# Rework of the w_out staging and the decay prefix sum in prepare: four staging slots, rounding shared between the vector and scalar engines, prefix sum in two halves

A Trainium2 kernel in raw Bass, reviewed for correctness before it was run.

## The reference

~~~python
import math
import jax, jax.numpy as jnp
from jax import lax
import numpy as np
D_MODEL = 1024
BATCH = 1
SEQ = 2048
DEPTH = 1
N_MEM = 256
GLA_HEADS = 4
GLA_DK = D_MODEL // 16
GLA_DV = D_MODEL // 8
GLA_RANK = 16
GLA_GATE_NORM = 16.0
GLA_CHUNK = 64
SB_HEADS = 4
SB_DH = D_MODEL // 16
SB_BLOCK = 128
SB_GROUPS = 8
MEM_HEADS = 4
MEM_DH = D_MODEL // 16
GLA_QK_W = GLA_HEADS * GLA_DK
GLA_V_W = GLA_HEADS * GLA_DV
SB_W = SB_HEADS * SB_DH
MEM_W = MEM_HEADS * MEM_DH
D_MIX = GLA_V_W + SB_W + MEM_W
SPLIT_NAMES = ("gla_q", "gla_k", "gla_v", "gla_gate", "gla_alpha",
               "sb_q", "sb_k", "sb_v", "sb_gate", "mem_q", "mem_gate")
SPLIT_SIZES = (GLA_QK_W, GLA_QK_W, GLA_V_W, GLA_V_W, GLA_RANK,
               SB_W, SB_W, SB_W, SB_W, MEM_W, MEM_W)
D_IN = 3088
ALPHA = (2.0 * DEPTH) ** 0.25
BETA = (8.0 * DEPTH) ** -0.25
LN_EPS = 1e-5
RMS_EPS = 1e-6
kernel_name = "gla_stickbreaking_memxattn_deepnorm_hybrid"
def _split_cols(proj):
    parts, off = [], 0
    for n in SPLIT_SIZES:
        parts.append(proj[..., off:off + n])
        off += n
    return parts
def _layer_norm(x, g, b):
    xf = x.astype(jnp.float32)
    mu = jnp.mean(xf, axis=-1, keepdims=True)
    var = jnp.mean(jnp.square(xf - mu), axis=-1, keepdims=True)
    return ((xf - mu) * lax.rsqrt(var + LN_EPS) * g + b).astype(x.dtype)
def _gla(q, k, v, log_a):
    B, T, H, dk = q.shape
    dv = v.shape[-1]
    n = T // GLA_CHUNK
    def to_chunks(t):
        return t.astype(jnp.float32).reshape(B, n, GLA_CHUNK, H, t.shape[-1]).transpose(1, 0, 3, 2, 4)
    qc = to_chunks(q) * (dk ** -0.5)
    kc, vc, gc = to_chunks(k), to_chunks(v), to_chunks(log_a)
    causal = jnp.asarray(np.tril(np.ones((GLA_CHUNK, GLA_CHUNK), dtype=bool)))
    def step(S, inp):
        qb, kb, vb, gb = inp
        G = jnp.cumsum(gb, axis=2)
        o_inter = jnp.einsum('bhck,bhkv->bhcv', qb * jnp.exp(G), S)
        diff = G[:, :, :, None, :] - G[:, :, None, :, :]
        decay = jnp.exp(jnp.where(causal[None, None, :, :, None], diff, -jnp.inf))
        A = jnp.einsum('bhik,bhjk,bhijk->bhij', qb, kb, decay)
        o_intra = jnp.einsum('bhij,bhjv->bhiv', A, vb)
        G_last = G[:, :, -1]
        k_dec = kb * jnp.exp(G_last[:, :, None, :] - G)
        S = jnp.exp(G_last)[..., None] * S + jnp.einsum('bhck,bhcv->bhkv', k_dec, vb)
        return S, o_inter + o_intra
    S0 = jnp.zeros((B, H, dk, dv), jnp.float32)
    _, o = lax.scan(step, S0, (qc, kc, vc, gc))
    return o.transpose(1, 0, 3, 2, 4).reshape(B, T, H, dv)
def _stick_breaking(q, k, v):
    B, T, H, d = q.shape
    nq = T // SB_BLOCK
    n_groups = math.gcd(nq, SB_GROUPS)
    gs = nq // n_groups
    qf = (q.astype(jnp.float32) * (d ** -0.5)).transpose(0, 2, 1, 3)
    kt = k.astype(jnp.float32).transpose(0, 2, 1, 3)
    vt = v.astype(jnp.float32).transpose(0, 2, 1, 3)
    tri_in = jnp.asarray(np.tril(np.ones((SB_BLOCK, SB_BLOCK), np.float32), -1))
    outs = []
    for g in range(n_groups):
        nb = (g + 1) * gs
        L = nb * SB_BLOCK
        k_g, v_g = kt[:, :, :L], vt[:, :, :L]
        tri_blk = jnp.asarray(np.tril(np.ones((nb, nb), np.float32), -1))
        key_pos = jnp.arange(L)
        q_g = qf[:, :, g * gs * SB_BLOCK:(g + 1) * gs * SB_BLOCK].reshape(
            B, H, gs, SB_BLOCK, d).transpose(2, 0, 1, 3, 4)
        starts = (g * gs + jnp.arange(gs, dtype=jnp.int32)) * SB_BLOCK
        def block(args, k_g=k_g, v_g=v_g, tri_blk=tri_blk, key_pos=key_pos, nb=nb, L=L):
            qblk, start = args
            z = jnp.einsum('bhqd,bhkd->bhqk', qblk, k_g)
            q_pos = start + jnp.arange(SB_BLOCK)
            mask = key_pos[None, :] < q_pos[:, None]
            lsn = jax.nn.log_sigmoid(-z)
            lf = jnp.where(mask, lsn, 0.0).reshape(B, H, SB_BLOCK, nb, SB_BLOCK)
            within = jnp.einsum('bhqnk,kj->bhqnj', lf, tri_in)
            across = jnp.einsum('bhqn,nm->bhqm', jnp.sum(lf, axis=-1), tri_blk)
            rest = (within + across[..., None]).reshape(B, H, SB_BLOCK, L)
            w = jnp.exp(jnp.where(mask, z + lsn + rest, -jnp.inf))
            return jnp.einsum('bhqk,bhkd->bhqd', w, v_g)
        o = lax.map(block, (q_g, starts))
        outs.append(o.transpose(1, 2, 0, 3, 4).reshape(B, H, gs * SB_BLOCK, d))
    o = jnp.concatenate(outs, axis=2)
    return o.transpose(0, 2, 1, 3).reshape(B, T, H * d)
def _mem_attn(q, mem, w_mkv):
    B, T, _ = q.shape
    kv = mem @ w_mkv
    km = kv[..., :MEM_W].reshape(B, N_MEM, MEM_HEADS, MEM_DH)
    vm = kv[..., MEM_W:].reshape(B, N_MEM, MEM_HEADS, MEM_DH)
    qh = q.reshape(B, T, MEM_HEADS, MEM_DH)
    s = jnp.einsum('bthd,bmhd->bhtm', qh, km).astype(jnp.float32) * (MEM_DH ** -0.5)
    p = jax.nn.softmax(s, axis=-1)
    o = jnp.einsum('bhtm,bmhd->bthd', p, vm.astype(jnp.float32))
    return o.reshape(B, T, MEM_W)
def _layer(x, mem, w_in, w_a2, b_a, gla_nw, w_mkv, w_out, ln_g, ln_b):
    B, T, _ = x.shape
    proj = x @ w_in
    gq, gk, gv, gg, ga, sq, sk, sv, sg, mq, mg = _split_cols(proj)
    log_a = jax.nn.log_sigmoid((ga @ w_a2 + b_a).astype(jnp.float32)) / GLA_GATE_NORM
    o_gla = _gla(gq.reshape(B, T, GLA_HEADS, GLA_DK), gk.reshape(B, T, GLA_HEADS, GLA_DK),
                 gv.reshape(B, T, GLA_HEADS, GLA_DV), log_a.reshape(B, T, GLA_HEADS, GLA_DK))
    o_gla = o_gla * lax.rsqrt(jnp.mean(jnp.square(o_gla), axis=-1, keepdims=True) + RMS_EPS) * gla_nw
    o_gla = o_gla.reshape(B, T, GLA_V_W)
    o_sb = _stick_breaking(sq.reshape(B, T, SB_HEADS, SB_DH), sk.reshape(B, T, SB_HEADS, SB_DH),
                           sv.reshape(B, T, SB_HEADS, SB_DH))
    o_mem = _mem_attn(mq, mem, w_mkv)
    mix = jnp.concatenate([o_gla * jax.nn.silu(gg.astype(jnp.float32)),
                           o_sb * jax.nn.silu(sg.astype(jnp.float32)),
                           o_mem * jax.nn.silu(mg.astype(jnp.float32))], axis=-1).astype(x.dtype)
    y = mix @ w_out
    return _layer_norm(ALPHA * x + y, ln_g, ln_b)
def setup_inputs(seed: int = 0) -> dict:
    key = jax.random.key(seed)
    ks = jax.random.split(key, 10)
    x = jax.random.normal(ks[0], (BATCH, SEQ, D_MODEL), jnp.float32)
    mem = jax.random.normal(ks[1], (BATCH, N_MEM, D_MODEL), jnp.float32)
    col_scale = np.full((D_IN,), D_MODEL ** -0.5, np.float32)
    off = 0
    for name, n in zip(SPLIT_NAMES, SPLIT_SIZES):
        if name in ("gla_v", "sb_v"):
            col_scale[off:off + n] *= BETA
        off += n
    w_in = jax.random.normal(ks[2], (DEPTH, D_MODEL, D_IN), jnp.float32) * jnp.asarray(col_scale)
    w_alpha2 = jax.random.normal(ks[3], (DEPTH, GLA_RANK, GLA_QK_W), jnp.float32) * GLA_RANK ** -0.5
    b_alpha = 0.1 * jax.random.normal(ks[4], (DEPTH, GLA_QK_W), jnp.float32)
    gla_norm_w = 1.0 + 0.02 * jax.random.normal(ks[5], (DEPTH, GLA_DV), jnp.float32)
    mkv_scale = np.concatenate([np.full((MEM_W,), D_MODEL ** -0.5, np.float32),
                                np.full((MEM_W,), D_MODEL ** -0.5 * BETA, np.float32)])
    w_mem_kv = jax.random.normal(ks[6], (DEPTH, D_MODEL, 2 * MEM_W), jnp.float32) * jnp.asarray(mkv_scale)
    w_out = jax.random.normal(ks[7], (DEPTH, D_MIX, D_MODEL), jnp.float32) * (D_MIX ** -0.5 * BETA)
    ln_g = 1.0 + 0.02 * jax.random.normal(ks[8], (DEPTH, D_MODEL), jnp.float32)
    ln_b = 0.02 * jax.random.normal(ks[9], (DEPTH, D_MODEL), jnp.float32)
    return {"x": x, "mem": mem, "w_in": w_in, "w_alpha2": w_alpha2, "b_alpha": b_alpha,
            "gla_norm_w": gla_norm_w, "w_mem_kv": w_mem_kv, "w_out": w_out,
            "ln_g": ln_g, "ln_b": ln_b}
def reference(x, mem, w_in, w_alpha2, b_alpha, gla_norm_w, w_mem_kv, w_out, ln_g, ln_b):
    for l in range(DEPTH):
        x = _layer(x, mem, w_in[l], w_alpha2[l], b_alpha[l], gla_norm_w[l], w_mem_kv[l],
                   w_out[l], ln_g[l], ln_b[l])
    return x
_drawn_inputs = setup_inputs
def setup_inputs(seed=0):
    import zlib
    import numpy as np
    out = dict(_drawn_inputs(seed))
    spreads = {}
    factors = {'mem': 6.657,
     'b_alpha': 6.255,
     'gla_norm_w': 43.02,
     'w_mem_kv': 5.744,
     'ln_g': 8.984,
     'ln_b': 8.555}
    for name, (base, spread) in spreads.items():
        noise = np.random.default_rng([zlib.crc32(name.encode()), seed]).standard_normal(out[name].shape)
        drawn = base * np.exp(spread * noise) if base else spread * noise
        out[name] = __import__('jax').numpy.asarray(drawn.astype(out[name].dtype))
    for name, factor in factors.items():
        out[name] = (out[name] * factor).astype(out[name].dtype)
    return out
~~~

## The kernel before

This version passed the check below.

Parts that the change does not touch are left out, as marked.

~~~python
import concourse.bass as bass
from concourse import mybir
from concourse.alu_op_type import AluOpType as ALU
from contextlib import ExitStack
F32 = mybir.dt.float32
F32R = mybir.dt.float32r
I32 = mybir.dt.int32
ACT = mybir.ActivationFunctionType
AX = mybir.AxisListType
ds = bass.ds
P = 128
T = 2048
D = 1024
KC = D // P
NT = T // P
BANK = 512
N_MEM = 256
GLA_H, DK, DV, RANK = 4, 64, 128, 16
SB_H, DH = 4, 64
MEM_H = 4
SCALE = DH ** -0.5
ALPHA = 2.0 ** 0.25
LN_EPS, RMS_EPS = 1e-5, 1e-6
GQ, GK, GV, GG, GA = 0, 256, 512, 1024, 1536
SQ, SK, SV, SG, MQ, MG = 1552, 1808, 2064, 2320, 2576, 2832
D_IN = 3088
HW = SB_H * DH
SIGMOID_SET, EXP_LN_SET = 2, 6
FIRST_COLS = [SQ, SQ + P, SK, SK + P, GV, GV + P, GV + 2 * P, GV + 3 * P, SV, SV + P]
GATES = [SG, SG + P, MG, MG + P]
REST_COLS = [c for h in range(SB_H) for c in (GQ + h * P, GG + h * P, GATES[h])] + [MQ, MQ + P, GA]
def make_identity(nc, ident):
    with ExitStack() as ctx:
        zeroed = ctx.enter_context(nc.semaphore("ident_zeroed"))
        made = ctx.enter_context(nc.semaphore("ident_made"))
# ... lines 36 to 43 left out
UNIT = 3 * KC
# ... lines 45 to 49 left out
def turn_x(nc, x, w_in, cols, w_raw, w_first, w_next, x_hi, x_lo, qk_hi, qk_lo, ident):
    XS, US = 4, 4
    PAIR = 2 * P
    with ExitStack() as ctx:
        sb = lambda n, s, d=F32: ctx.enter_context(nc.sbuf_tensor(n, s, d))
        sem = lambda n: ctx.enter_context(nc.semaphore(n))
# ... lines 56 to 58 left out
        xt = ctx.enter_context(nc.psum_tensor("xt", [P, 2, D], F32))
        qa = ctx.enter_context(nc.psum_tensor("qa", [P, US, BANK], F32))
# ... lines 61 to 86 left out
        def _(sp):
# ... lines 88 to 91 left out
            for s in range(2):
                sp.dma_start(w_raw[s][:, :, :], w_columns(w_in, cols[s])).then_inc(w_loaded[s], 16)
            load_x(2)
            load_x(3)
# ... lines 96 to 105 left out
            for s in range(2):
                sp.dma_start(w_raw[s][:, :, :], w_columns(w_in, cols[2 + s])).then_inc(w_loaded[s], 16)
            for s in range(2, XS):
                reload(NT // XS - 2, s)
# ... lines 110 to 128 left out
        def _(act):
            for s in range(2):
                act.sem_inc(q_stored[s], 32)
            def tile(t, s, n):
# ... lines 133 to 135 left out
                if isinstance(t, int) and t == 1:
                    for g in range(2):
                        act.wait_ge(w_loaded[g], 16)
                        nc.scalar.activation(w_first[0][:, g], w_raw[g][:, :, :], ACT.Copy).then_inc(w_rounded, 1)
            def pair(j, parity):
                act.wait_ge(q_stored[parity], (j - parity) * 16 + 32)
# ... lines 142 to 153 left out
        def _(pool):
            for g in range(2):
                pool.wait_ge(w_loaded[g], 32)
                nc.gpsimd.tensor_copy(w_next[0][:, g], w_raw[g][:, :, :]).then_inc(next_rounded, 1)
        @block.vector
        def _(dve):
# ... lines 160 to 179 left out
def project_first(nc, w_in, cols, w_raw, w_pairs, x_hi, x_lo, qk_hi, qk_lo, v_nat, v_hi, v_lo):
    K_ROUNDS, V_ROUNDS = 1, 2
    ROUNDS = K_ROUNDS + V_ROUNDS + 1
    NU, NC = 8, T // BANK
    assert len(cols) == 2 * ROUNDS + 2
    SB_V = (K_ROUNDS + V_ROUNDS) * NU
    in_parts = list(range(K_ROUNDS * NU)) + list(range(SB_V, SB_V + NU))
    with ExitStack() as ctx:
        sb = lambda n, s, d=F32: ctx.enter_context(nc.sbuf_tensor(n, s, d))
        sem = lambda n: ctx.enter_context(nc.semaphore(n))
# ... lines 190 to 192 left out
        acc = ctx.enter_context(nc.psum_tensor("acc", [P, NU, BANK], F32))
# ... lines 194 to 203 left out
        def _(sp):
            for g in range(2, len(cols)):
                if g >= 4:
                    sp.wait_ge(w_split, g - 3)
                sp.dma_start(w_raw[g % 2][:, :, :], w_columns(w_in, cols[g])).then_inc(w_loaded[g % 2], 16)
        @block.gpsimd
        def _(pool):
            for g in range(2, len(cols)):
                r = g // 2
                pool.wait_ge(w_loaded[g % 2], r * 16)
                if r >= 2:
                    pool.wait_ge(acc_ready, (r - 1) * NU)
                nc.gpsimd.tensor_copy(w_pairs[r % 2][0][:, g % 2], w_raw[g % 2][:, :, :]).then_inc(w_rounded, 1)
        @block.tensor
        def _(pe):
# ... lines 219 to 293 left out
def stick_and_project(nc, w_in, cols, w_raw, w, x_hi, x_lo, qk_hi, qk_lo, v_hi, v_lo, projT, mq_hi, mq_lo, sbT, ident):
    PIECE = BANK
# ... lines 296 to 302 left out
    NP = len(pieces)
    last_piece = {p[0]: n for n, p in enumerate(pieces)}
    first_piece = {p[0]: n for n, p in reversed(list(enumerate(pieces)))}
    NC = T // BANK
    PER_HEAD = 3
    NU = PER_HEAD * NC
    TAIL = len(cols) - SB_H * PER_HEAD
    AB = 3
    OPENING = 3 * UNIT
    BESIDE = NP - 2
# ... lines 313 to 316 left out
    OT = 2
    assert NP % 4 == 0 and (2 * NU) % AB == 0 and NU % 2 == 0 and OPENING <= NC * UNIT
    LOADS = 6 * 16
    def is_gate(u):
        return u // NC > 0
    with ExitStack() as ctx:
        sb = lambda n, s, d=F32: ctx.enter_context(nc.sbuf_tensor(n, s, d))
        sem = lambda n: ctx.enter_context(nc.semaphore(n))
# ... lines 325 to 335 left out
        acc = ctx.enter_context(nc.psum_tensor("unit_acc", [P, AB, BANK], F32))
        zs = ctx.enter_context(nc.psum_tensor("zs", [P, 2, PIECE], F32))
        tb = ctx.enter_context(nc.psum_tensor("tb", [P, 2, BANK], F32))
        ob = ctx.enter_context(nc.psum_tensor("ob", [P, 2, P], F32))
# ... lines 340 to 362 left out
        mq_lo_stored = [sem(f"mq_lo_stored{s}") for s in range(2)]
        mq_units = [u for u in range(len(cols) * NC) if cols[u // NC] in (MQ, MQ + P)]
        assert mq_units[0] >= SB_H * NU and mq_units[0] % 2 == 0
        mq_lo_out = beta
# ... lines 367 to 374 left out
        def _(sp):
            def load_qk(h):
                k, q = slice(HW + h * DH, HW + (h + 1) * DH), slice(h * DH, (h + 1) * DH)
                if h:
                    sp.wait_ge(z_ready, h * NP)
                for part, cols_ in enumerate((slice(0, PIECE), slice(PIECE, T))):
                    for half in range(2):
                        rows = slice(half * DH, (half + 1) * DH)
                        for sb_, dram in ((k_hi, qk_hi[k]), (k_lo, qk_lo[k]), (q_both, (qk_hi, qk_lo)[half][q])):
                            sp.dma_start(sb_[rows, cols_].bitcast(F32), dram[:, cols_]).then_inc(qk_loaded[part], 16)
            def load_v(h):
# ... lines 386 to 390 left out
            def load_weights(g):
                if g < len(cols):
                    sp.wait_ge(w_split, g)
                    sp.dma_start(w_raw[:, :, :], w_columns(w_in, cols[g])).then_inc(w_loaded, 16)
            def store_unit(u):
                g, c = u // NC, u % NC
                rows = 2 * RANK if cols[g] == GA else P
                sp.wait_ge(evacuated, AB + u + 1)
                if u in mq_units:
                    row = cols[g] - MQ
                    sp.dma_start(mq_hi[row:row + P, c * BANK:(c + 1) * BANK], staged[:, u % 2, :]).then_inc(stored[u % 2], 16)
                    sp.dma_start(mq_lo[row:row + P, c * BANK:(c + 1) * BANK], mq_lo_out[:, u % 2, :]
                                 ).then_inc(mq_lo_stored[u % 2], 16)
                    return load_weights(g + 2) if c == 0 else None
                sp.dma_start(projT[cols[g]:cols[g] + rows, c * BANK:(c + 1) * BANK], staged[0:rows, u % 2, :]
                             ).then_inc(stored[u % 2], 16)
                if c == 0:
# ... lines 408 to 419 left out
            for h in range(SB_H):
                events = [(unit_step[u], 1, u) for u in range(NU)] + [(last_piece[i] + 1, 0, i) for i in range(OT - 1, NT, OT)]
                for step, is_unit, n in sorted(events):
# ... lines 423 to 426 left out
                    else:
                        if n == NT - 1 and h < SB_H - 1:
                            load_v(h + 1)
                        store_out(h, n)
            for u in range(SB_H * NU, len(cols) * NC):
                store_unit(u)
            for s in range(2):
                sp.wait_ge(stored[s], 16 + len(cols) * NC // 2 * 16)
                sp.wait_ge(out_stored[s], 32 + SB_H * NT // OT // 2 * 32)
                sp.wait_ge(mq_lo_stored[s], len(mq_units) // 2 * 16)
# ... lines 437 to 451 left out
        def _(act):
# ... lines 453 to 455 left out
            def head(h, parity):
# ... lines 457 to 476 left out
                def round_weights(u):
                    g = parity * PER_HEAD + u // NC + 2
                    act.wait_ge(w_loaded, (h - parity) * (PER_HEAD * 16) + (g - 1) * 16)
                    act.wait_ge(acc_ready, h * NU + (u + 1 + AB))
                    nc.scalar.activation(w[0][:, g % 2], w_raw[:, :, :], ACT.Copy).then_inc(w_rounded, 1)
                sigmoids(0)
                sigmoids(1)
# ... lines 484 to 491 left out
            heads(act, head)
            for u in range(SB_H * NU, len(cols) * NC):
                if u in mq_units:
                    act.wait_ge(acc_ready, u + 1 + AB)
                    act.wait_ge(stored[u % 2], (u // 2 + 1) * 16)
                    nc.scalar.activation(staged[:, u % 2, :].bitcast(F32R), acc[:, u % AB, :], ACT.Copy).then_inc(mq_rounded, 1)
                if u == (SB_H * PER_HEAD + 1) * NC - 1:
                    act.wait_ge(w_loaded, (len(cols) - 2) * 16)
                    act.wait_ge(acc_ready, u + 1 + AB)
                    nc.scalar.activation(w[0][:, 0, :, 0:RANK], w_raw[:, :, 0:RANK], ACT.Copy).then_inc(w_rounded, 1)
        @block.vector
        def _(dve):
# ... lines 504 to 510 left out
            def head(h, parity):
                def weights(p):
# ... lines 513 to 523 left out
                    nc.vector.tensor_tensor_scan(prod[:, p % 2, 0:n][:, ::-1], k, k, initial,
                                                 ALU.mult, ALU.bypass).then_inc(scanned, 1)
                    dve.wait_ge(scanned, h * NP + (p + 1))
                    nc.vector.tensor_tensor(prod[:, p % 2, 1:n + 1], beta[:, p % 2, 0:n],
                                            prod[:, p % 2, 1:n + 1], ALU.mult).then_inc(w_done, 1)
                def evacuate(u):
                    bank, out = acc[:, (parity * NU + u) % AB, :], staged[:, u % 2, :]
                    if is_gate(u):
                        dve.wait_ge(gate_sig, h * (NU - NC) + (u - NC + 1))
                        nc.vector.tensor_tensor(out, out, bank, ALU.mult).then_inc(evacuated, 1)
                    else:
                        dve.wait_ge(acc_ready, h * NU + (u + 1 + AB))
                        dve.wait_ge(stored[u % 2], h * (NU // 2 * 16) + (u // 2 * 16 + 16))
                        nc.vector.tensor_copy(out, bank).then_inc(evacuated, 1)
                def split_weights(u):
                    s = slot(parity, u)
                    dve.wait_ge(w_rounded, h * PER_HEAD + (u // NC + 1))
                    nc.vector.tensor_tensor(w[1][:, s], w_raw[:, :, :], w[0][:, s].bitcast(F32),
                                            ALU.subtract).then_inc(w_split, 1)
                def finish(i):
# ... lines 544 to 549 left out
                    nc.vector.tensor_tensor(out_sb[:, s, i % OT, :], out_sb[:, s, i % OT, :], ob[:, 1, :],
                                            ALU.add).then_inc(o_done, 1)
                for u in units_at(-1):
                    evacuate(u)
# ... lines 554 to 570 left out
            heads(dve, head)
            for u in range(SB_H * NU, len(cols) * NC):
                if u in mq_units:
                    n = u - mq_units[0]
# ... lines 575 to 583 left out
                if u == (SB_H * PER_HEAD + 1) * NC - 1:
                    dve.wait_ge(w_rounded, SB_H * PER_HEAD + 1)
                    nc.vector.tensor_tensor(w[0][:, 0, :, RANK:2 * RANK], w_raw[:, :, 0:RANK], w[0][:, 0, :, 0:RANK].bitcast(F32),
                                            ALU.subtract).then_inc(w_split, 1)
        @block.tensor
        def _(pe):
# ... lines 590 to 636 left out
                scores(1)
                pe.wait_ge(v_loaded, h * 32 + 32)
                for p in range(NP):
                    if p + 2 < NP:
                        scores(p + 2)
                    products(h, parity, products_before(p), products_before(p + 1))
                    transpose(p)
                    if p:
                        product(p - 1)
                product(NP - 1)
            heads(pe, head)
            products(0, 0, SB_H * NU * UNIT, (len(cols) - 1) * NC * UNIT)
            pe.wait_ge(w_split, len(cols))
            for c in range(NC):
                u = (len(cols) - 1) * NC + c
                pe.wait_ge(evacuated, u + 1)
                for k in range(KC):
                    for xp in (x_hi, x_lo):
                        last = nc.tensor.matmul(acc[:, u % AB, :], w[0][:, 0, k, :], xp[:, k, c * BANK:(c + 1) * BANK],
                                                start=(k == 0 and xp is x_hi), stop=(k == KC - 1 and xp is x_lo))
                last.then_inc(acc_ready, 1)
LEVELS = [64, 32, 16, 8, 4, 2, 1]
NL = len(LEVELS)
PAIRS = GLA_H // 2
W = PAIRS * P
MB = N_MEM // P
def prepare(nc, projT, mem, w_kv, w_alpha2, b_alpha, w_out, gsum, qk, fac, km_hi, km_lo, vm, w_hi, w_lo, level_mask, eye, ident):
    LA_C = BANK
    NLA = T // LA_C
    NL_OUT = PAIRS * NLA
    RS = 3
    with ExitStack() as ctx:
        sb = lambda n, s, d=F32: ctx.enter_context(nc.sbuf_tensor(n, s, d))
        sem = lambda n: ctx.enter_context(nc.semaphore(n))
        low = sb("low", [2 * RANK, T])
        w2 = sb("w2", [2 * RANK, GLA_H * DK])
        b2 = sb("b2", [P, PAIRS])
        logit = sb("logit", [P, PAIRS, T])
        soft = sb("soft", [P, PAIRS, T])
        within = sb("within", [P, T])
        mem_in = sb("mem_in", [P, MB, D])
        memT = sb("memT", [P, KC, N_MEM])
        w_sb = sb("w_sb", [P, 2, KC, HW])
        w_raw = sb("wo_raw", [P, RS, D])
        ps = ctx.enter_context(nc.psum_tensor("pre_ps", [P, 8, BANK], F32))
        low_loaded, mem_loaded = sem("low_loaded"), sem("mem_loaded")
        wkv_loaded = [sem(f"wkv_loaded{n}") for n in range(2)]
        wo_loaded = [sem(f"wo_loaded{s}") for s in range(RS)]
        wo_rounded, wo_split = sem("wo_rounded"), sem("wo_split")
        logit_ready, logit_out = sem("logit_ready"), sem("logit_out")
        soft_step, log_done, dve_step, pool_step = sem("soft_step"), sem("log_done"), sem("pre_dve"), sem("pre_pool")
        summed, first_g, first_diffs, first_abs = sem("summed"), sem("first_g"), sem("first_diffs"), sem("first_abs")
        memT_ps, memT_done, kv_ps = sem("memT_ps"), sem("memT_done"), sem("kv_ps")
        km_done, km_copied, first_qk_loaded = sem("km_done"), sem("km_copied"), sem("first_qk_loaded")
        block = ctx.enter_context(nc.Block())
        @block.sync
        def _(sp):
            sp.dma_start(low[:, :], projT[GA:GA + 2 * RANK, :]).then_inc(low_loaded, 16)
            for part in range(2):
                sp.dma_start(w2[part * RANK:(part + 1) * RANK, :], w_alpha2[0]).then_inc(low_loaded, 16)
            with nc.allow_non_contiguous_dma(reason="256 biases, once"):
                sp.dma_start(b2[:, :], b_alpha[0].rearrange("(a p) -> p a", p=P)).then_inc(low_loaded, 16)
            sp.dma_start(mem_in[:, :, :], mem[0].rearrange("(b p) d -> p b d", p=P)).then_inc(mem_loaded, 16)
            def load_w_out(k):
                if k >= RS:
                    sp.wait_ge(wo_split, k - RS + 1)
                sp.dma_start(w_raw[:, k % RS], w_out[0, k * P:(k + 1) * P, :]).then_inc(wo_loaded[k % RS], 16)
            for n in range(2):
                sp.dma_start(w_sb[:, n], w_kv[0].rearrange("(k p) c -> p k c", p=P)[:, :, n * HW:(n + 1) * HW]
                             ).then_inc(wkv_loaded[n], 16)
                load_w_out(n)
            for k in range(2, KC):
                load_w_out(k)
            load_keys_queries(sp, projT, qk, 0, 0, first_qk_loaded)
            sp.wait_ge(km_done, 4)
            for km in (km_hi, km_lo):
                for half in range(2):
                    rows, other = slice(half * DH, (half + 1) * DH), slice((1 - half) * DH, (2 - half) * DH)
                    sp.dma_start(km[other, half::2, :].bitcast(F32), km[rows, half::2, :].bitcast(F32)).then_inc(km_copied, 16)
            sp.wait_ge(km_copied, 64)
            sp.wait_ge(first_qk_loaded, 32)
        @block.gpsimd
        def _(pool):
            nc.gpsimd.memset(level_mask[:, :, :], 1.0).then_inc(pool_step, 1)
            pool.wait_ge(pool_step, 1)
            for l, c in enumerate(LEVELS):
                for n, (base, sign) in enumerate(((0, 1), (c - 1, -1))):
                    view = level_mask[:, l, :].rearrange("p (h b r) -> p h b r", h=GLA_H, r=c)
                    nc.gpsimd.affine_select(out=view, in_=view, compare_op=ALU.is_ge, fill=0.0, base=base,
                                            pattern=[[0, GLA_H], [-2 * c * sign, P // (2 * c)], [0, c]],
                                            channel_multiplier=sign).then_inc(pool_step, 1)
                    pool.wait_ge(pool_step, 2 + 2 * l + n)
            pool.wait_ge(first_g, 1)
            subtract_references(nc, fac).then_inc(first_diffs, 1)
        @block.tensor
        def _(pe):
            pe.wait_ge(low_loaded, 64)
            for n in range(NL_OUT):
                a, c = n // NLA, n % NLA
                if n >= 2:
                    pe.wait_ge(logit_out, n - 1)
                nc.tensor.matmul(ps[:, n % 2, :], w2[:, a * P:(a + 1) * P], low[:, c * LA_C:(c + 1) * LA_C],
# ... lines 739 to 745 left out
            pe.wait_ge(memT_done, MB)
            pe.wait_ge(wkv_loaded[0], 16)
            for a in range(2):
                for k in range(KC):
                    last = nc.tensor.matmul(ps[:, 6 + a, 0:N_MEM], w_sb[:, 0, k, a * P:(a + 1) * P], memT[:, k, :],
                                            start=(k == 0), stop=(k == KC - 1))
            last.then_inc(kv_ps, 1)
            pe.wait_ge(wkv_loaded[1], 16)
            for b in range(MB):
                for k in range(KC):
                    last = nc.tensor.matmul(ps[:, 2 + b, 0:HW], memT[:, k, b * P:(b + 1) * P], w_sb[:, 1, k, :],
                                            start=(k == 0), stop=(k == KC - 1))
            last.then_inc(kv_ps, 1)
        @block.scalar
        def _(act):
            for n in range(NL_OUT):
                a, c = n // NLA, n % NLA
                cols = slice(c * LA_C, (c + 1) * LA_C)
                act.wait_ge(logit_ready, n + 1)
                nc.scalar.activation(logit[:, a, cols], ps[:, n % 2, :], ACT.Identity, bias=b2[:, a:a + 1])
                nc.scalar.activation(soft[:, a, cols], ps[:, n % 2, :], ACT.Abs, bias=b2[:, a:a + 1]).then_inc(logit_out, 1)
                if c == NLA - 1:
                    act.wait_ge(logit_out, n + 1)
                    nc.scalar.activation(soft[:, a, :], soft[:, a, :], ACT.Exp, scale=-1.0).then_inc(soft_step, 1)
            act.wait_ge(soft_step, PAIRS)
            for a in range(PAIRS):
                nc.scalar.activation(soft[:, a, :], soft[:, a, :], ACT.Ln, bias=1.0).then_inc(log_done, 1)
            def round_w_out(k):
                act.wait_ge(wo_loaded[k % RS], (k // RS + 1) * 16)
                nc.scalar.activation(w_hi[:, k, :], w_raw[:, k % RS, :], ACT.Copy).then_inc(wo_rounded, 1)
            for k in range(KC // 2):
                round_w_out(k)
            act.wait_ge(summed, PAIRS)
            copy_g(nc, fac, gsum, 0).then_inc(first_g, 1)
            for k in range(KC // 2, KC):
                round_w_out(k)
            act.wait_ge(first_diffs, 1)
            nc.scalar.activation(fac[:, :, :], fac[:, :, :], ACT.Abs).then_inc(first_abs, 1)
            act.wait_ge(first_abs, 1)
            nc.scalar.activation(fac[:, :, :], fac[:, :, :], ACT.Exp, scale=-1.0)
        @block.vector
        def _(dve):
            nc.vector.memset(within[:, :], 1.0).then_inc(dve_step, 1)
            for h in range(GLA_H):
                nc.vector.tensor_copy(eye[:, h * P:(h + 1) * P], ident[:, :])
            dve.wait_ge(dve_step, 1)
            nc.vector.memset(within[:, :].rearrange("p (n c) -> p n c", c=P)[:, :, 0:1], 0.0).then_inc(dve_step, 1)
            for b in range(MB):
                dve.wait_ge(memT_ps, b + 1)
                nc.vector.tensor_copy(memT[:, :, b * P:(b + 1) * P], ps[:, 2 + 2 * b:4 + 2 * b, :].rearrange(
                    "p b (k t) -> p (b k) t", t=P)).then_inc(memT_done, 1)
            def split_w_out(k):
                dve.wait_ge(wo_rounded, k + 1)
                nc.vector.tensor_tensor(w_lo[:, k, :], w_raw[:, k % RS, :], w_hi[:, k, :].bitcast(F32),
                                        ALU.subtract).then_inc(wo_split, 1)
            for a in range(PAIRS):
                dve.wait_ge(log_done, a + 1)
                nc.vector.scalar_tensor_tensor(soft[:, a, :], logit[:, a, :], 0.0, soft[:, a, :], ALU.min,
                                               ALU.subtract).then_inc(dve_step, 1)
                dve.wait_ge(dve_step, 3 + a)
                nc.vector.tensor_tensor_scan(gsum[:, a, :], within[:, :], soft[:, a, :], 0.0, ALU.mult, ALU.add
                                             ).then_inc(summed, 1)
            for k in range(KC // 2):
                split_w_out(k)
            dve.wait_ge(kv_ps, 1)
            halves = [(slice(half * DH, (half + 1) * DH), half) for half in range(2)]
            for rows, half in halves:
                nc.vector.tensor_copy(km_hi[rows, half::2, :], ps[rows, 6:8, 0:N_MEM]).then_inc(km_done, 1)
            dve.wait_ge(km_done, 2)
            for rows, half in halves:
                nc.vector.tensor_tensor(km_lo[rows, half::2, :], ps[rows, 6:8, 0:N_MEM], km_hi[rows, half::2, :].bitcast(F32),
                                        ALU.subtract).then_inc(km_done, 1)
            for k in range(KC // 2, KC):
                split_w_out(k)
            dve.wait_ge(kv_ps, 2)
            nc.vector.tensor_copy(vm[:, :, :], ps[:, 2:4, 0:HW])
NF = NL + 2
TO_END, FROM_START = NL, NL + 1
def tile_rows(projT, row, n, t):
    return projT[row:row + n * P, ds(t * P, P)].rearrange("(c p) t -> p c t", p=P)
def load_keys_queries(sp, projT, qk, s, t, loaded):
    for at, row in ((0, GK), (W, GQ)):
        sp.dma_start(qk[:, s, at:at + W].rearrange("p (a t) -> p a t", t=P), tile_rows(projT, row, PAIRS, t)
                     ).then_inc(loaded, 16)
def copy_g(nc, fac, gsum, t):
    return nc.scalar.activation(fac[:, FROM_START, :].rearrange("p (a t) -> p a t", t=P),
                                gsum[:, :, ds(t * P, P)], ACT.Copy, scale=1.0 / 16.0)
def subtract_references(nc, fac):
    g = fac[:, FROM_START, :]
    for l, c in enumerate(LEVELS):
        gm = g.rearrange("p (n h c) -> p n h c", h=2, c=c)[:, :, 0:1, c - 1:c].rearrange("p n a b -> p n (a b)")
        view = lambda ap: ap.rearrange("p (n c) -> p n c", c=2 * c)
        nc.gpsimd.tensor_tensor(view(fac[:, l, :]), view(g), gm.to_broadcast([P, W // (2 * c), 2 * c]), ALU.subtract)
    view = lambda ap: ap.rearrange("p (n c) -> p n c", c=P)
    return nc.gpsimd.tensor_tensor(view(fac[:, TO_END, :]), view(g), view(g)[:, :, P - 1:P].to_broadcast([P, PAIRS, P]),
                                   ALU.subtract)
def done(n, back=0):
    return n + (3 - back)
def mix_and_project(nc, x, sbT, projT, v_nat, mq_hi, mq_lo, gla_nw, ln_g, ln_b, gsum, qk, fac, km_hi, km_lo, vm, w_hi, w_lo, level_mask, eye, ident, out):
    LAST = NT - 1
    with ExitStack() as ctx:
        sb = lambda n, s, d=F32: ctx.enter_context(nc.sbuf_tensor(n, s, d))
        sems = []
        def sem(name):
            sems.append(ctx.enter_context(nc.semaphore(name)))
            return sems[-1]
        v_sb = sb("gv_sb", [P, 2, GLA_H * DV])
        m = sb("m", [P, 2, NF, W])
        spread = sb("spread", [P, NL, PAIRS, 2, P // 2])
        end_decay = sb("end_decay", [P, 2, PAIRS])
        kd = sb("kd", [P, W])
        att = sb("att", [P, GLA_H, P])
        state = sb("state", [P, 2, PAIRS, DV])
        square_sum = sb("square_sum", [P, GLA_H])
        rms = sb("rms", [P, GLA_H])
# ... lines 861 to 882 left out
        bank = ctx.enter_context(nc.psum_tensor("bank", [P, 8, BANK], F32))
# ... lines 884 to 890 left out
        qk_loaded = [ctx.enter_context(nc.semaphore(f"qk_loaded{s}")) for s in range(2)]
        v_loaded = [ctx.enter_context(nc.semaphore(f"gv_loaded{s}")) for s in range(2)]
        mq_loaded, gate_loaded, x_loaded, sb_loaded = (
            ctx.enter_context(nc.semaphore(n)) for n in ("mq_loaded", "gate_loaded", "xr_loaded", "sb_loaded"))
        out_stored = [ctx.enter_context(nc.semaphore(f"out_stored{s}")) for s in range(2)]
# ... lines 896 to 915 left out
        overlaid = ctx.enter_context(nc.semaphore("overlaid"))
        refined = [ctx.enter_context(nc.semaphore(n)) for n in ("rms_refined", "dev_refined")]
# ... lines 918 to 925 left out
        def head_rows(h):
            return slice(h % 2 * DK, h % 2 * DK + DK)
        def blocks(ap, c):
            return ap.rearrange("p (n h c) -> p n h c", h=2, c=c)
# ... lines 930 to 933 left out
        def _(sp):
# ... lines 935 to 950 left out
            def step(t, s, y1=True):
# ... lines 952 to 957 left out
                sp.nop(nofuse=True)
                for half, part in enumerate((mq_hi, mq_lo)):
                    sp.dma_start(mq[half * DH:(half + 1) * DH, :, :].bitcast(F32),
                                 part.rearrange("(h d) t -> d h t", d=DH)[:, :, ds(t * P, P)]).then_inc(mq_loaded, 16)
                sp.wait_ge(sb_gated, done(t, 1))
# ... lines 963 to 983 left out
        def _(pool):
# ... lines 985 to 993 left out
            def weigh(t, s, back):
                pool.wait_ge(scaled, done(t, back))
                pool.nop(nofuse=True)
                nc.gpsimd.tensor_tensor(y[:, s, :], y[:, s, :], ln_w[:, :], ALU.mult).then_inc(weighted, 1)
            def gate_stick(t, back):
                pool.wait_ge(sb_loaded, t * 32 + 32 * (1 - back))
                pool.nop(nofuse=True)
                nc.gpsimd.tensor_tensor(sb_parts[:, 0], sb_parts[:, 0], sb_parts[:, 1], ALU.add).then_inc(sb_added, 1)
                pool.wait_ge(sb_added, done(t, back))
                pool.wait_ge(gate_loaded, t * 48 + 48 * (1 - back))
                pool.wait_ge(lo_done, done(t, back + 1))
                pool.nop(nofuse=True)
                nc.gpsimd.tensor_tensor(gated[:, GLA_H:GLA_H + 2, :], sb_parts[:, 0], gate[:, GLA_H:GLA_H + 2, :],
                                        ALU.mult).then_inc(sb_gated, 1)
            pool.wait_ge(consts_loaded, 48)
            def step(t, s):
# ... lines 1010 to 1025 left out
        def _(act):
# ... lines 1027 to 1029 left out
            def take_g(t):
                act.wait_ge(m_done, done(t, 1))
                act.wait_ge(fac_done, done(t, 1))
                copy_g(nc, fac, gsum, t).then_inc(g_copied, 1)
            def factors(t, s):
                act.wait_ge(diffs, done(t))
# ... lines 1036 to 1083 left out
            def spread_queries(t, s):
                act.wait_ge(m_done, done(t))
                for n, levels in ((1, (4, 5, 6)), (0, (0, 1, 2, 3))):
                    for b in (2, 3) if n else (0, 1):
                        act.wait_ge(lev_ready[b], done(t, 1))
                    for l in levels:
                        c = LEVELS[l]
                        for half in range(2):
                            rows = slice(half * DK, (half + 1) * DK)
                            last = nc.scalar.activation(
                                spread[rows, l, :, half, :].rearrange("p a (b r) -> p a b r", r=c),
                                m[rows, s, l, :].rearrange("p (a b u r) -> p a b u r", a=PAIRS, u=2, r=c)[:, :, :, 1, :], ACT.Copy)
                    last.then_inc(spread_done[n], 1)
            act.wait_ge(consts_set, 4)
# ... lines 1098 to 1130 left out
        def _(dve):
# ... lines 1132 to 1138 left out
            def multiply(t, s):
# ... lines 1140 to 1148 left out
                nc.vector.tensor_tensor(m[:, s, FROM_START, :], qk[:, s, W:2 * W], fac[:, FROM_START, :],
                                        ALU.mult).then_inc(m_done, 1)
            n_overlay = {l: n for n, l in enumerate((4, 5, 6, 0, 1, 2, 3, NL))}
            def overlay(t, b):
# ... lines 1153 to 1177 left out
            def refine(n, t, back, root, value, scale, addend):
                width = root.shape[-1]
                v, a = newton[:, n, 0:width], newton[:, n, GLA_H:GLA_H + width]
                at = t * 4 + (8 - 4 * back)
                nc.vector.tensor_scalar(v, value, scale, addend, ALU.mult, ALU.add).then_inc(refined[n], 1)
                nc.vector.scalar_tensor_tensor(a, root, -0.5, root, ALU.mult, ALU.mult).then_inc(refined[n], 1)
                dve.wait_ge(refined[n], at + 2)
                nc.vector.tensor_tensor(a, a, v, ALU.mult).then_inc(refined[n], 1)
                dve.wait_ge(refined[n], at + 3)
                nc.vector.scalar_tensor_tensor(root, a, 1.5, root, ALU.add, ALU.mult).then_inc(refined[n], 1)
                dve.wait_ge(refined[n], at + 4)
            def take_gla(t):
# ... lines 1190 to 1192 left out
                nc.vector.scalar_tensor_tensor(
                    mixed[:, 0:GLA_H * DV].rearrange("p (h d) -> p h d", d=DV), o_ps.rearrange("p (h d) -> p h d", d=DV),
                    SCALE, rms[:, :].rearrange("p (h a) -> p h a", a=1).to_broadcast([P, GLA_H, DV]),
                    ALU.mult, ALU.mult).then_inc(o_read, 1)
            def maxima(t):
                dve.wait_ge(s_ready, done(t))
# ... lines 1199 to 1201 left out
                dve.wait_ge(max_done, done(t))
                nc.vector.tensor_scalar(top[:, :], top[:, :], -SCALE, None, ALU.mult).then_inc(top_done, 1)
            def take_memory(t):
                dve.wait_ge(exp_done, done(t))
# ... lines 1206 to 1208 left out
                nc.vector.tensor_tensor(mixed[:, GLA_H * DV:GLA_H * DV + HW].rearrange("p (h d) -> p h d", d=DH),
                                        mo_ps.rearrange("p (h d) -> p h d", d=DH),
                                        inverse[:, :].rearrange("p (h a) -> p h a", a=1).to_broadcast([P, MEM_H, DH]),
                                        ALU.mult).then_inc(mo_read, 1)
            def gating(t, back):
                dve.wait_ge(mt_ready, done(t, back))
# ... lines 1215 to 1219 left out
                nc.vector.tensor_tensor(gated[:, GLA_H + 2:KC, :], parts[:, GLA_H:GLA_H + 2, :], gate[:, GLA_H + 2:KC, :],
                                        ALU.mult).then_inc(gated_done, 1)
            def lower_part(t, s, back):
                dve.wait_ge(hi_done, done(t, back))
# ... lines 1224 to 1226 left out
            def residual(t, s, c, back):
# ... lines 1228 to 1232 left out
                nc.vector.scalar_tensor_tensor(y[:, s, cols], x_sb[:, cols], ALPHA, bank[:, Y0 + c, :],
                                               ALU.mult, ALU.add).then_inc(y_read[c], 1)
            def statistics(t, s, back):
                dve.wait_ge(y_read[1], done(t, back))
# ... lines 1237 to 1242 left out
            def normalise(t, s, back):
                dve.wait_ge(rstd_done, done(t, back))
                refine(1, t, back, rstd[:, s:s + 1], mean_var[:, s, 1:2], 1.0, LN_EPS)
                nc.vector.tensor_scalar(y[:, s, :], y[:, s, :], mean_var[:, s, 0:1], rstd[:, s:s + 1],
                                        ALU.subtract, ALU.mult).then_inc(scaled, 1)
            def shift(t, s, back):
                dve.wait_ge(weighted, done(t, back))
                nc.vector.tensor_tensor(y[:, s, :], y[:, s, :], ln_c[:, :], ALU.add).then_inc(final, 1)
            multiply(0, 0)
            dve.wait_ge(consts_set, 4)
# ... lines 1253 to 1433 left out
def last_stage(nc, x, mem, w_alpha2, b_alpha, gla_norm_w, w_mem_kv, w_out, ln_g, ln_b, sbT, projT, v_nat, mq_hi, mq_lo, ident, out):
    with ExitStack() as ctx:
        sb = lambda n, s, d=F32: ctx.enter_context(nc.sbuf_tensor(n, s, d))
# ... lines 1437 to 1448 left out
def project_and_stick(nc, x, w_in, projT, qk_hi, qk_lo, v_nat, v_hi, v_lo, mq_hi, mq_lo, sbT, ident):
    with ExitStack() as ctx:
        sb = lambda c, n, s, d=F32: c.enter_context(nc.sbuf_tensor(n, s, d))
# ... lines 1452 to 1462 left out
def hybrid_layer(nc, x, mem, w_in, w_alpha2, b_alpha, gla_norm_w, w_mem_kv, w_out, ln_g, ln_b, out):
    projT = nc.dram_tensor("projT", (D_IN, T), F32).ap()
    qk_hi = nc.dram_tensor("qk_hi", (2 * HW, T), F32).ap()
    qk_lo = nc.dram_tensor("qk_lo", (2 * HW, T), F32).ap()
    v_nat = nc.dram_tensor("v_nat", (T, GLA_H * DV), F32).ap()
    v_hi = nc.dram_tensor("v_hi", (T, HW), F32).ap()
    v_lo = nc.dram_tensor("v_lo", (T, HW), F32).ap()
    mq_hi = nc.dram_tensor("mq_hi", (HW, T), F32).ap()
    mq_lo = nc.dram_tensor("mq_lo", (HW, T), F32).ap()
    sbT = nc.dram_tensor("sbT", (2, HW, T), F32).ap()
    with ExitStack() as ctx:
        ident = ctx.enter_context(nc.sbuf_tensor("ident", [P, P], F32))
# ... lines 1475 to 1477 left out
INPUTS = ["x", "mem", "w_in", "w_alpha2", "b_alpha", "gla_norm_w", "w_mem_kv", "w_out", "ln_g", "ln_b"]
def kernel(**inputs):
# ... lines 1480 to 1484 left out
    for name in INPUTS:
        a = np.ascontiguousarray(inputs[name])
        arrays[f"in_{name}"] = a
        args.append(nc.dram_tensor(f"in_{name}", a.shape, mybir.dt.from_np(a.dtype), kind="ExternalInput").ap())
    out = nc.dram_tensor("out", (1, T, D), F32, kind="ExternalOutput").ap()
# ... lines 1490 to 1493 left out
~~~

## The change

The preparation phase should load the output weights earlier and take rounding work off the scalar engine while it is busy with the Exp and Ln passes. The staging ring grows from three to four slots, and the first four row blocks of `w_out` are rounded and split on the vector engine; the scalar engine rounds the remaining four. The extra slot is paid for by halving the `within` mask, so the prefix sum runs as two scans of 1024 columns per pair. The weight loads are moved ahead of each half of `w_kv` in the sync queue.

~~~diff
--- before.py
+++ after.py
@@ -663,18 +663,18 @@
 def prepare(nc, projT, mem, w_kv, w_alpha2, b_alpha, w_out, gsum, qk, fac, km_hi, km_lo, vm, w_hi, w_lo, level_mask, eye, ident):
     LA_C = BANK
     NLA = T // LA_C
     NL_OUT = PAIRS * NLA
-    RS = 3
+    RS = 4
     with ExitStack() as ctx:
         sb = lambda n, s, d=F32: ctx.enter_context(nc.sbuf_tensor(n, s, d))
         sem = lambda n: ctx.enter_context(nc.semaphore(n))
         low = sb("low", [2 * RANK, T])
         w2 = sb("w2", [2 * RANK, GLA_H * DK])
         b2 = sb("b2", [P, PAIRS])
         logit = sb("logit", [P, PAIRS, T])
         soft = sb("soft", [P, PAIRS, T])
-        within = sb("within", [P, T])
+        within = sb("within", [P, T // 2])
         mem_in = sb("mem_in", [P, MB, D])
         memT = sb("memT", [P, KC, N_MEM])
         w_sb = sb("w_sb", [P, 2, KC, HW])
         w_raw = sb("wo_raw", [P, RS, D])
@@ -701,12 +701,13 @@
                 if k >= RS:
                     sp.wait_ge(wo_split, k - RS + 1)
                 sp.dma_start(w_raw[:, k % RS], w_out[0, k * P:(k + 1) * P, :]).then_inc(wo_loaded[k % RS], 16)
             for n in range(2):
+                for k in range(2 * n, 2 * n + 2):
+                    load_w_out(k)
                 sp.dma_start(w_sb[:, n], w_kv[0].rearrange("(k p) c -> p k c", p=P)[:, :, n * HW:(n + 1) * HW]
                              ).then_inc(wkv_loaded[n], 16)
-                load_w_out(n)
-            for k in range(2, KC):
+            for k in range(4, KC):
                 load_w_out(k)
             load_keys_queries(sp, projT, qk, 0, 0, first_qk_loaded)
             sp.wait_ge(km_done, 4)
             for km in (km_hi, km_lo):
@@ -772,13 +773,13 @@
                 nc.scalar.activation(soft[:, a, :], soft[:, a, :], ACT.Ln, bias=1.0).then_inc(log_done, 1)
             def round_w_out(k):
                 act.wait_ge(wo_loaded[k % RS], (k // RS + 1) * 16)
                 nc.scalar.activation(w_hi[:, k, :], w_raw[:, k % RS, :], ACT.Copy).then_inc(wo_rounded, 1)
-            for k in range(KC // 2):
+            for k in range(KC // 2, KC - 2):
                 round_w_out(k)
-            act.wait_ge(summed, PAIRS)
+            act.wait_ge(summed, 2 * PAIRS)
             copy_g(nc, fac, gsum, 0).then_inc(first_g, 1)
-            for k in range(KC // 2, KC):
+            for k in range(KC - 2, KC):
                 round_w_out(k)
             act.wait_ge(first_diffs, 1)
             nc.scalar.activation(fac[:, :, :], fac[:, :, :], ACT.Abs).then_inc(first_abs, 1)
             act.wait_ge(first_abs, 1)
@@ -797,17 +798,21 @@
             def split_w_out(k):
                 dve.wait_ge(wo_rounded, k + 1)
                 nc.vector.tensor_tensor(w_lo[:, k, :], w_raw[:, k % RS, :], w_hi[:, k, :].bitcast(F32),
                                         ALU.subtract).then_inc(wo_split, 1)
+            for k in range(KC // 2):
+                dve.wait_ge(wo_loaded[k % RS], (k // RS + 1) * 16)
+                nc.vector.tensor_copy(w_hi[:, k, :], w_raw[:, k % RS, :]).then_inc(wo_rounded, 1)
+                split_w_out(k)
             for a in range(PAIRS):
                 dve.wait_ge(log_done, a + 1)
                 nc.vector.scalar_tensor_tensor(soft[:, a, :], logit[:, a, :], 0.0, soft[:, a, :], ALU.min,
                                                ALU.subtract).then_inc(dve_step, 1)
                 dve.wait_ge(dve_step, 3 + a)
-                nc.vector.tensor_tensor_scan(gsum[:, a, :], within[:, :], soft[:, a, :], 0.0, ALU.mult, ALU.add
-                                             ).then_inc(summed, 1)
-            for k in range(KC // 2):
-                split_w_out(k)
+                for half in range(2):
+                    cols = slice(half * T // 2, (half + 1) * T // 2)
+                    nc.vector.tensor_tensor_scan(gsum[:, a, cols], within[:, :], soft[:, a, cols], 0.0, ALU.mult, ALU.add
+                                                 ).then_inc(summed, 1)
             dve.wait_ge(kv_ps, 1)
             halves = [(slice(half * DH, (half + 1) * DH), half) for half in range(2)]
             for rows, half in halves:
                 nc.vector.tensor_copy(km_hi[rows, half::2, :], ps[rows, 6:8, 0:N_MEM]).then_inc(km_done, 1)
~~~

## The check

The check is the build for the chip, then a run in the instruction-level simulator with its race detector on. The run must end, and the outputs must be finite and agree with the reference within bounds. The ways it can end:

A. it passes
B. a data race: two accesses to the same memory (SBUF, PSUM or DRAM) that nothing orders, a PSUM bank conflict among them
C. a semaphore race: a wait that different increments can meet, or an increment or clear that is not ordered with a wait and can change what the wait sees
D. deadlock or hang: instructions wait on each other for ever, whether the build finds the cycle, the simulator stops, or the run times out
E. NaN or inf turns up in an output or on the way
F. wrong values: finite, but they differ from the reference by more than the check allows
G. a read of memory that was never written or still holds another tile's data, or an access out of bounds
H. the build refuses the kernel: no space, an operand or instruction that the hardware rules do not allow, or a check of the builder such as low-precision accumulation
I. the chip stops the program with an error

## The review, before the run

**`wo_rounded`, the place that deserves the least trust.** Before the change only the scalar engine incremented it, so `dve.wait_ge(wo_rounded, k + 1)` meant that blocks 0..k were rounded. Now the vector engine increments it for k = 0..3 through `nc.vector.tensor_copy(w_hi[:, k, :], ...).then_inc(wo_rounded, 1)`. The scalar engine increments it for k = 4..7 through `round_w_out`. The wait still counts a plain total.

What holds back the scalar engine's first increment, block 4:
- It follows both `Ln` passes. These depend on `logit_ready`, that is on PE and ACT work, and on no vector work.
- It waits for `wo_loaded[0]` at 32. Load 4 waits for `wo_split >= 4 - 4 + 1 = 1`, so only vector split 0 precedes it.

Nothing orders it after vector copies 1, 2 and 3. Block 5 needs `wo_split >= 2`, so it is ordered only after split 1. Blocks 6 and 7 follow `act.wait_ge(summed, 2 * PAIRS)` and are safe.

The vector waits in turn:
- k = 0 waits for 1. Block 4 cannot have been rounded, so only copy 0 can meet it.
- k = 1 waits for 2. Copy 0 plus copy 1 meets it, and so does copy 0 plus ACT block 4.
- k = 2 waits for 3. Copies 0 and 1 plus ACT block 4 meet it without copy 2.
- k = 3 waits for 4. Copies 0 to 2 plus ACT block 4, or copies 0 and 1 plus ACT blocks 4 and 5, meet it without copy 3.

A wait met by the wrong increment lets the subtract read `w_hi[:, k, :]` before the copy just in front of it has landed. The Trainium skill's VectorE page says that issue order on that engine does not make a same-engine read-after-write safe without a semaphore.

The overlap is not remote. The vector engine reaches its copies only after `memT_ps`, when PE has finished the logits. At that time ACT has only its last logits, one `Exp` and two `Ln` passes left. Even if the ACT increment lands late in a given run, it stays unordered with these waits. A separate semaphore for the vector copies would close this.

**`w_raw` slots.** Load k waits for `wo_split >= k - 3`. Split k-4 follows its copy, and the two `wo_loaded` increments on each slot are separated by that chain. This is safe apart from the weakened meaning of the `wo_rounded` wait.

**Deadlock.** The sync engine issues loads 0 to 3 and both `w_kv` halves before its first blocking wait. Vector splits 0 to 3 need only those loads and `memT_ps`. ACT blocks 4 and 5 need splits 0 and 1. `summed` needs `log_done`, which ACT gives before block 4. Loads 6 and 7 need splits 2 and 3. There is no cycle.

**Late splits.** k = 4..7 wait for 5..8. The total is 4 + 4 = 8, so the counts match.

**Prefix sum.** `within` now has 1024 columns, a whole number of 128-column groups, and its first column is zeroed. Each half therefore restarts correctly with initial 0.0. There are 2 × 2 = 4 increments of `summed`, which matches `2 * PAIRS`. `dve_step` still counts to `3 + a`.

**Space.** One more slot of D fp32 adds 4 KiB per partition and the shorter `within` returns 4 KiB. One semaphore is added.

**Numerics and dtypes.** A vector copy from fp32 into the float32r tile already appears for `km_hi`. `w_lo` is still raw minus the rounded value. The vector and scalar engines write disjoint k rows of `w_hi`.

**PSUM.** No bank use changes. The memT copies still precede `memT_done`, and the km and vm reads still follow `kv_ps`.

Chances: A 8%, B 6%, C 81%, D 1%, E 1%, F 1%, G 1%, H 1%, I 0%.

Forecast: C

## The result

The version failed with a semaphore race.

~~~text
SemaphoreRace: Activation (I-7830) increments semaphore 166:wo_rounded from 4 to 5 and is not ordered after DVE (I-7863)'s wait for it >= 2, which can be met by DVE (I-7861) (incremented it to 2) and also by this update: on hardware the wait may pass after either.
~~~

## The repair

A later version passed the same check. Against the failing version:

~~~diff
--- before.py
+++ after.py
@@ -676,19 +676,20 @@
         within = sb("within", [P, T // 2])
         mem_in = sb("mem_in", [P, MB, D])
         memT = sb("memT", [P, KC, N_MEM])
         w_sb = sb("w_sb", [P, 2, KC, HW])
         w_raw = sb("wo_raw", [P, RS, D])
         ps = ctx.enter_context(nc.psum_tensor("pre_ps", [P, 8, BANK], F32))
         low_loaded, mem_loaded = sem("low_loaded"), sem("mem_loaded")
         wkv_loaded = [sem(f"wkv_loaded{n}") for n in range(2)]
         wo_loaded = [sem(f"wo_loaded{s}") for s in range(RS)]
-        wo_rounded, wo_split = sem("wo_rounded"), sem("wo_split")
+        wo_rounded = [sem("wo_rounded_first"), sem("wo_rounded_rest")]
+        wo_split = sem("wo_split")
         logit_ready, logit_out = sem("logit_ready"), sem("logit_out")
         soft_step, log_done, dve_step, pool_step = sem("soft_step"), sem("log_done"), sem("pre_dve"), sem("pre_pool")
         summed, first_g, first_diffs, first_abs = sem("summed"), sem("first_g"), sem("first_diffs"), sem("first_abs")
         memT_ps, memT_done, kv_ps = sem("memT_ps"), sem("memT_done"), sem("kv_ps")
         km_done, km_copied, first_qk_loaded = sem("km_done"), sem("km_copied"), sem("first_qk_loaded")
         block = ctx.enter_context(nc.Block())
         @block.sync
         def _(sp):
             sp.dma_start(low[:, :], projT[GA:GA + 2 * RANK, :]).then_inc(low_loaded, 16)
@@ -767,19 +768,19 @@
                 nc.scalar.activation(soft[:, a, cols], ps[:, n % 2, :], ACT.Abs, bias=b2[:, a:a + 1]).then_inc(logit_out, 1)
                 if c == NLA - 1:
                     act.wait_ge(logit_out, n + 1)
                     nc.scalar.activation(soft[:, a, :], soft[:, a, :], ACT.Exp, scale=-1.0).then_inc(soft_step, 1)
             act.wait_ge(soft_step, PAIRS)
             for a in range(PAIRS):
                 nc.scalar.activation(soft[:, a, :], soft[:, a, :], ACT.Ln, bias=1.0).then_inc(log_done, 1)
             def round_w_out(k):
                 act.wait_ge(wo_loaded[k % RS], (k // RS + 1) * 16)
-                nc.scalar.activation(w_hi[:, k, :], w_raw[:, k % RS, :], ACT.Copy).then_inc(wo_rounded, 1)
+                nc.scalar.activation(w_hi[:, k, :], w_raw[:, k % RS, :], ACT.Copy).then_inc(wo_rounded[1], 1)
             for k in range(KC // 2, KC - 2):
                 round_w_out(k)
             act.wait_ge(summed, 2 * PAIRS)
             copy_g(nc, fac, gsum, 0).then_inc(first_g, 1)
             for k in range(KC - 2, KC):
                 round_w_out(k)
             act.wait_ge(first_diffs, 1)
             nc.scalar.activation(fac[:, :, :], fac[:, :, :], ACT.Abs).then_inc(first_abs, 1)
             act.wait_ge(first_abs, 1)
@@ -790,24 +791,24 @@
             for h in range(GLA_H):
                 nc.vector.tensor_copy(eye[:, h * P:(h + 1) * P], ident[:, :])
             dve.wait_ge(dve_step, 1)
             nc.vector.memset(within[:, :].rearrange("p (n c) -> p n c", c=P)[:, :, 0:1], 0.0).then_inc(dve_step, 1)
             for b in range(MB):
                 dve.wait_ge(memT_ps, b + 1)
                 nc.vector.tensor_copy(memT[:, :, b * P:(b + 1) * P], ps[:, 2 + 2 * b:4 + 2 * b, :].rearrange(
                     "p b (k t) -> p (b k) t", t=P)).then_inc(memT_done, 1)
             def split_w_out(k):
-                dve.wait_ge(wo_rounded, k + 1)
+                dve.wait_ge(wo_rounded[k // (KC // 2)], k % (KC // 2) + 1)
                 nc.vector.tensor_tensor(w_lo[:, k, :], w_raw[:, k % RS, :], w_hi[:, k, :].bitcast(F32),
                                         ALU.subtract).then_inc(wo_split, 1)
             for k in range(KC // 2):
                 dve.wait_ge(wo_loaded[k % RS], (k // RS + 1) * 16)
-                nc.vector.tensor_copy(w_hi[:, k, :], w_raw[:, k % RS, :]).then_inc(wo_rounded, 1)
+                nc.vector.tensor_copy(w_hi[:, k, :], w_raw[:, k % RS, :]).then_inc(wo_rounded[0], 1)
                 split_w_out(k)
             for a in range(PAIRS):
                 dve.wait_ge(log_done, a + 1)
                 nc.vector.scalar_tensor_tensor(soft[:, a, :], logit[:, a, :], 0.0, soft[:, a, :], ALU.min,
                                                ALU.subtract).then_inc(dve_step, 1)
                 dve.wait_ge(dve_step, 3 + a)
                 for half in range(2):
                     cols = slice(half * T // 2, (half + 1) * T // 2)
                     nc.vector.tensor_tensor_scan(gsum[:, a, cols], within[:, :], soft[:, a, cols], 0.0, ALU.mult, ALU.add
~~~

## Why

**The fault.** Two engines increment one semaphore, and the waits count only the total. The vector engine rounds blocks 0 to 3 with `nc.vector.tensor_copy(w_hi[:, k, :], w_raw[:, k % RS, :]).then_inc(wo_rounded, 1)`. The scalar engine rounds blocks 4 to 7 in `round_w_out` and increments the same `wo_rounded`. The vector engine then relies on `dve.wait_ge(wo_rounded, k + 1)` to mean that blocks 0 to k are rounded. That held while one engine did all the rounding in order. It no longer does.

**Tying the message to the code.** Only `split_w_out(1)` waits for 2, so the wait of I-7863 is that one. I-7861, which brought the semaphore to 2 on the vector engine, is then the copy of block 1.

I-7830 is the scalar rounding of block 4, because every later scalar rounding is ordered after the wait for 2:
- Block 5 needs load 5. `sp.wait_ge(wo_split, k - RS + 1)` holds that load for `wo_split >= 2`, which is split 1, and split 1 follows the wait for 2.
- Blocks 6 and 7 follow `act.wait_ge(summed, 2 * PAIRS)`, and the vector engine scans only after split 3.

Of the vector engine's splits, block 4 needs only split 0, through `wo_split >= 1`. Split 0 comes before the copy of block 1 and before the wait for 2. Nothing else holds block 4 behind that wait.

So copy 0 plus copy 1 makes 2, and copy 0 plus scalar block 4 also makes 2. In the second case the subtract of block 1 may start while copy 1 is unfinished.

In this run the scalar increment took the count "from 4 to 5". All four vector copies had therefore counted first, and the wait was met by the right increment. The checker reports the missing order, not an overlap that occurred.

By the same count, the waits for 3 and 4 are weak too. Copies 0 and 1 plus block 4 make 3, and copies 0 to 2 plus block 4 make 4. The message names only the wait for 2.

**The repair.** `wo_rounded` becomes a list of two semaphores. The vector copies increment `wo_rounded[0]` and the scalar roundings increment `wo_rounded[1]`. The wait becomes `dve.wait_ge(wo_rounded[k // (KC // 2)], k % (KC // 2) + 1)`:
- k = 0..3 waits on the first semaphore for 1..4;
- k = 4..7 waits on the second for 1..4.

Each semaphore now has one engine that increments it in order, so value n means its first n blocks are rounded. This is a cure, because no scalar increment can stand in for a vector copy. All three kinds of edit are needed: the two semaphores, the two increments and the indexed wait. Setting `wo_split = sem("wo_split")` on its own line only follows from the list.

Four slots, the halved `within`, the two scans, the reordered loads and the new `summed` count stand unchanged in the version that passed. None of them is the fault, though the four slots decide which split load 4 waits for: with `RS = 3` it would wait for `wo_split >= 2`, and the wait for 2 would be ordered while the wait for 3 stayed weak.

**Not settled.** No timing is shown, so how close block 4 can come to copies 1 to 3 is unknown. The load of block 4 starts only after split 0, which gives the vector engine some lead. No line makes that lead a guarantee.

## On a chip

It could do harm: if the scalar increment lands early, the subtract may read `w_hi[:, k, :]` before the vector copy has landed, and `w_lo` is then silently wrong. The Trainium skill's page "VectorE: DVE Perf Modes" says that issue order on that engine does not make a same-engine read-after-write safe without a semaphore. The simulated run took the harmless order, and no run on a chip is shown.

## The review in hindsight

The review was right. The deciding step was to stop treating `wo_rounded` as a per-block count after a second engine began to increment it, and to ask what holds back the first scalar increment. It followed `wo_loaded[0]` at 32 to load 4, then to `wo_split >= 1`, and concluded that "only vector split 0 precedes it".

That gave the exact alternative in the message: for the wait for 2, "Copy 0 plus copy 1 meets it, and so does copy 0 plus ACT block 4." It also excluded the wait for 1 and cleared blocks 6 and 7 through `summed`.

It separated order from timing with "Even if the ACT increment lands late in a given run, it stays unordered with these waits." The run went that way, with the scalar increment arriving at 4 to 5. The fix it suggested, a separate semaphore for the vector copies, is what the repair does.

## What to carry to other kernels

When part of a loop's work moves to another engine, look at every semaphore that the old engine incremented alone. A wait for less than the final total says which items are done only while one producer increments in order, or while other waits order the producers. For each threshold, list every mix of increments that reaches it, and look for a line that excludes the wrong mixes. If there is none, the wait is unsound, even when the final totals agree and the run happens to take the right order. A semaphore for each producer is one repair; check then that each producer's increments come in order.
